# A change to a kernel

A Trainium2 kernel in Tile. Each change is traced through the code before it is run; then its result is given, and at the end why.

## The inputs

From the reference program:

~~~python
D_MODEL = 2048
BATCH = 1
SEQ = 256
DEPTH = 1
MIX_WIDTH = D_MODEL
POOL_WIDTH = MIX_WIDTH // 2
POOL_WINDOWS = (2, 4, 8, 16)
POOL_GROUP = POOL_WIDTH // len(POOL_WINDOWS)
ATTN_WIDTH = MIX_WIDTH - POOL_WIDTH
HEAD_DIM = 128
N_HEADS = ATTN_WIDTH // HEAD_DIM
DILATED_PATTERNS = ((128, 1), (512, 4), (2048, 16))
MAX_WINDOW = max(w for w, _ in DILATED_PATTERNS)
Q_BLOCK = 128
IN_WIDTH = POOL_WIDTH + 3 * ATTN_WIDTH
D_FF = 4 * D_MODEL
NORM_EPS = 1e-6
N_MEM = 256
D_MIX = D_MODEL
D_DELTA = D_MIX // 2
D_CONV = D_MIX - D_DELTA
DN_HEADS = 8
DN_HEAD_DIM = D_DELTA // DN_HEADS
DN_CONV_W = 4
DN_CHUNK = 64
CF_CONV_W = 31
XA_HEADS = 4
XA_HEAD_DIM = D_MODEL // XA_HEADS
D_FF_2 = 4 * D_MODEL
EPS = 1e-6
D_IN = 4 * D_DELTA + 2 * DN_HEADS + 2 * D_CONV
_drawn_inputs = setup_inputs
def setup_inputs(seed=0):
    out = dict(first_inputs(seed))
    for name, value in second_inputs(seed + 1).items():
        if name != "x":
            out[name + "_2"] = value
    return out
def setup_inputs(seed=0):
    import zlib
    import numpy as np
    out = dict(_drawn_inputs(seed))
    spreads = {}
    factors = {'norm_mix_g_2': 3.596,
     'dn_norm_g_2': 8.0,
     'cf_dw_b_2': 3.221,
     'cf_ln_g_2': 20.3,
     'cf_ln_b_2': 23.556,
     'norm_xa_g_2': 8.0,
     'norm_mem_g_2': 8.0,
     'norm_mlp_g_2': 12.62,
     'norm_final_g_2': 22.649}
    for name, (base, spread) in spreads.items():
        noise = np.random.default_rng([zlib.crc32(name.encode()), seed]).standard_normal(out[name].shape)
        drawn = base * np.exp(spread * noise) if base else spread * noise
        out[name] = __import__('jax').numpy.asarray(drawn.astype(out[name].dtype))
    for name, factor in factors.items():
        out[name] = (out[name] * factor).astype(out[name].dtype)
    return out
~~~

## The kernel

This version passes the check below.

~~~python
import math
from contextlib import ExitStack
import numpy as np
import concourse.bacc as bacc
import concourse.bass as bass
import concourse.tile as tile
from concourse import mybir
from concourse.bass_utils import run_bass_kernel_spmd
F32 = mybir.dt.float32
F32R = mybir.dt.float32r
I32 = mybir.dt.int32
AF = mybir.ActivationFunctionType
ALU = mybir.AluOpType
AX = mybir.AxisListType
D = 2048
T = 256
KT = D // 128
EPS = 1e-6
HEADS = 8
WINDOWS = (2, 4, 8, 16)
PATTERNS = ((128, 1), (512, 4), (2048, 16))
SLOPES = [2.0 ** (-8.0 * (h + 1) / HEADS) for h in range(HEADS)]
NEG = -1.0e30
NT = 10
NB = 7
NRAW = 4
MEM_LAG = 11
RSQRT_SEED = 0x5F3759DF
VEC_COLS = [
    ("g_mix", 16), ("pool_scale", 8), ("g_pool", 8), ("g_attn", 8), ("g_mlp", 16),
    ("g_fin", 16), ("g_mix2", 16), ("g_dn", 1), ("cf_b", 8), ("ln_g", 8), ("ln_b", 8),
    ("g_xa", 16), ("g_mem", 16), ("g_mlp2", 16), ("g_fin2", 16),
    ("dn_w", 96), ("cf_w", 248), ("a_log", 8), ("dt_bias", 8),
]
VEC_OFF = {}
_o = 0
for _n, _w in VEC_COLS:
    VEC_OFF[_n] = (_o, _w)
    _o += _w
NVEC = _o
CON_COLS = [
    ("ident", 128), ("dist", 384), ("logc", 384), ("tri", 128), ("mid", 128),
    ("after", 128), ("causal", 128), ("winv", 16),
]
CON_OFF = {}
_o = 0
for _n, _w in CON_COLS:
    CON_OFF[_n] = (_o, _w)
    _o += _w
NCON = _o
def shape_constants():
    p = np.arange(128)
    c = np.zeros((128, NCON), np.float32)
    def put(name, v):
        o, w = CON_OFF[name]
        c[:, o:o + w] = v
    put("ident", np.eye(128))
    d0 = p[:, None] - p[None, :]
    d1 = 128 + p[:, None] - np.arange(256)[None, :]
    d = np.concatenate([d0, d1], axis=1)
    cnt = sum(((d >= 0) & (d <= w) & (d % s == 0)).astype(int) for w, s in PATTERNS)
    put("dist", np.where(cnt > 0, d, 0))
    put("logc", np.where(cnt > 0, np.log(np.maximum(cnt, 1)), NEG))
    s, t = p[:, None], p[None, :]
    put("tri", s <= t)
    put("mid", ((s >= 64) & (s <= t)).astype(int) - ((s < 64) & (s > t)).astype(int))
    put("after", s > t)
    put("causal", np.where(s <= t, 0.0, NEG))
    put("winv", np.broadcast_to(1.0 / (np.arange(16) + 1.0), (128, 16)))
    return c
def build(ctx, tc, a):
    nc = tc.nc
    PSUM = bass.MemoryType.PSUM
    cp = ctx.enter_context(tc.tile_pool(name="cp", bufs=1))
    wp = ctx.enter_context(tc.tile_pool(name="wp", bufs=3))
    p2 = ctx.enter_context(tc.tile_pool(name="p2", bufs=57))
    tp = ctx.enter_context(tc.tile_pool(name="tp", bufs=3))
    mm = ctx.enter_context(tc.tile_pool(name="mm", bufs=4, space=PSUM))
    sm = ctx.enter_context(tc.tile_pool(name="sm", bufs=4, space=PSUM))
    dp = ctx.enter_context(tc.tile_pool(name="dp", bufs=1, space=bass.MemoryType.DRAM))
    vec = cp.tile([128, NVEC], F32, name="vec")
    con = cp.tile([128, NCON], F32, name="con")
    ones = cp.tile([128, 1], F32, name="ones")
    avg = cp.tile([128, 128], F32, name="avg")
    def V(name, i=None, n=1):
        o, w = VEC_OFF[name]
        if i is None:
            return vec[:, o:o + w]
        return vec[:, o + i:o + i + n]
    def C(name):
        o, w = CON_OFF[name]
        return con[:, o:o + w]
    ident = C("ident")
    def big(dt=F32, name="b"):
        return p2.tile([128, 512], dt, name=name, tag="p2")
    class Packed:
        def __init__(self, n, name):
            self.t = [big(F32, name) for _ in range((n + 1) // 2)]
        def __getitem__(self, i):
            return self.t[i // 2][:, (i % 2) * 256:(i % 2) * 256 + 256]
    def tmp(name="t", w=256, dt=F32):
        return tp.tile([128, w], dt, name=name, tag="t", bufs=NT)
    def bg(name, w=256):
        return tp.tile([128, w], F32, name=name, tag="bg", bufs=NB)
    def long(name):
        return tp.tile([128, 256], F32, name=name, tag="long", bufs=8)
    def tiny(w, tag="y", bufs=8):
        return tp.tile([128, w], F32, name=tag, tag=f"{tag}{w}", bufs=bufs)
    def psum(name="ps"):
        return sm.tile([128, 512], F32, name=name, tag="sm")
    def mul(out, x, y, eng=None):
        (eng or nc.vector).tensor_mul(out, x, y)
    def add(out, x, y, eng=None):
        (eng or nc.vector).tensor_add(out, x, y)
    def stt(out, x, s, y, op0, op1):
        nc.vector.scalar_tensor_tensor(out=out, in0=x, scalar=s, in1=y, op0=op0, op1=op1)
    share = {"every": 0, "n": 0}
    def wload(src, parts=1, hook=None):
        raw = wp.tile([128, 1024], F32, name="raw", tag="raw", bufs=NRAW)
        hi = wp.tile([128, 1024], F32R, name="wH", tag="wH", bufs=3)
        lo = wp.tile([128, 1024], F32R, name="wL", tag="wL", bufs=3)
        n = 1024 // parts
        for i in range(parts):
            c = slice(i * n, i * n + n)
            nc.sync.dma_start(out=raw[:, c], in_=src[:, c])
            if hook:
                hook()
            nc.scalar.copy(hi[:, c], raw[:, c])
            share["n"] += 1
            eng = nc.gpsimd if share["every"] and share["n"] % share["every"] == 0 else nc.vector
            eng.tensor_sub(lo[:, c], raw[:, c], hi[:, c].bitcast(F32))
        return hi, lo
    def split(src, scale=None, name="a"):
        t = big(F32R, name)
        if scale is None:
            nc.scalar.copy(t[:, :256], src)
            nc.vector.tensor_sub(t[:, 256:], src, t[:, :256].bitcast(F32))
        else:
            nc.scalar.activation(t[:, :256], src, AF.Copy, scale=scale)
            stt(t[:, 256:], src, scale, t[:, :256].bitcast(F32), ALU.mult, ALU.subtract)
        return t
    def halves(ps, p=128):
        c = tmp("c")
        nc.scalar.copy(c[:p], ps[:p, 256:])
        s = tmp("s")
        add(s[:p], ps[:p, :256], c[:p])
        return s
    class Queue:
        def __init__(self, width):
            self.width, self.todo, self.active = width, [], []
        def put(self, task):
            self.todo.append(task)
        def step(self):
            while self.todo and len(self.active) < self.width:
                if self.todo[0] is None:
                    if self.active:
                        break
                    self.todo.pop(0)
                    continue
                self.active.append(self.todo.pop(0))
            for g in list(self.active):
                if next(g, STOP) is STOP:
                    self.active.remove(g)
        def drain(self):
            while self.todo or self.active:
                self.step()
    STOP = object()
    queues = []
    def pump():
        for q in queues:
            q.step()
    def gemm_f(W, groups, at, evac, first=None, hook=None):
        nkg = len(at) // 8
        for group in groups:
            ps = {f: mm.tile([128, 512], F32, name="mm", tag="mm") for f in group}
            for kg in range(nkg):
                for f in group:
                    hi, lo = wload(W(f, kg), 4 if hook and f == group[0] and kg == 0 else 1, hook)
                    for k in range(8):
                        x = at[kg * 8 + k]
                        start = kg == 0 and k == 0
                        last = kg == nkg - 1 and k == 7
                        w = slice(k * 128, k * 128 + 128)
                        nc.tensor.matmul(ps[f], lhsT=hi[:, w], rhs=x, start=start, stop=False)
                        nc.tensor.matmul(ps[f][:, :256], lhsT=lo[:, w], rhs=x[:, :256],
                                         start=False, stop=last)
            if first:
                first()
            first = hook = None
            for f in group:
                evac(f, ps[f])
                pump()
    def gemm_t(W, ns, at, evac):
        for n in ns:
            ps = [mm.tile([128, 512], F32, name="mt", tag="mm") for _ in range(2)]
            for kg in range(8):
                hi, lo = wload(W(n, kg))
                for k in range(2):
                    x = at[kg * 2 + k]
                    first = kg == 0 and k == 0
                    last = kg == 7 and k == 1
                    w = slice(k * 512, k * 512 + 512)
                    for t in range(2):
                        xh = x[:, t * 128:t * 128 + 128]
                        xl = x[:, 256 + t * 128:256 + t * 128 + 128]
                        nc.tensor.matmul(ps[t], lhsT=xh, rhs=hi[:, w], start=first, stop=False)
                        nc.tensor.matmul(ps[t], lhsT=xh, rhs=lo[:, w], start=False, stop=False)
                        nc.tensor.matmul(ps[t], lhsT=xl, rhs=hi[:, w], start=False, stop=last)
                if kg % 2 == 1 and kg < 7:
                    pump()
            for t in range(2):
                evac(n, t, ps[t])
            pump()
    def rsqrt(v, w):
        r = tiny(w, "r")
        ri = r.bitcast(I32)
        nc.vector.tensor_scalar(out=ri, in0=v.bitcast(I32), scalar1=1, scalar2=None,
                                op0=ALU.logical_shift_right)
        nc.vector.tensor_scalar(out=ri, in0=ri, scalar1=-1, scalar2=RSQRT_SEED,
                                op0=ALU.mult, op1=ALU.add)
        h = tiny(w, "h")
        nc.vector.tensor_scalar(out=h, in0=v, scalar1=-0.5, scalar2=None, op0=ALU.mult)
        t = tiny(w, "t")
        for _ in range(3):
            mul(t, r, r)
            mul(t, t, h)
            stt(r, t, 1.5, r, ALU.add, ALU.mult)
        return r
    class Stat:
        def __init__(self):
            self.acc = long("acc")
            self.n = 0
        def add_sq(self, src, scale=1.0, eng=None):
            if self.n == 0:
                nc.scalar.activation(self.acc, src, AF.Square, scale=scale)
            else:
                q = bg("sq")
                nc.scalar.activation(q, src, AF.Square, scale=scale)
                add(self.acc, self.acc, q, eng or nc.gpsimd)
            self.n += 1
        def mean(self, n, eps=EPS):
            ps = psum()
            for t in range(2):
                nc.tensor.matmul(ps[:, t:t + 1], lhsT=self.acc[:, t * 128:t * 128 + 128], rhs=ones,
                                 start=True, stop=True)
            v = tiny(2, "v")
            nc.vector.tensor_scalar(out=v, in0=ps[:, :2], scalar1=1.0 / n, scalar2=eps,
                                    op0=ALU.mult, op1=ALU.add)
            return v
        def rstd(self, n):
            return rsqrt(self.mean(n), 2)
    def bcast(r):
        ps = psum()
        for t in range(2):
            nc.tensor.matmul(ps[:, t * 128:t * 128 + 128], lhsT=r[:, t:t + 1].to_broadcast([128, 128]),
                             rhs=ident, start=True, stop=True)
        b = long("rb")
        nc.scalar.copy(b, ps[:, :256])
        return b
    X = Packed(KT, "X")
    nc.sync.dma_start(out=vec[:, :16], in_=a["vec"][:, :16])
    nc.vector.memset(ones, 1.0)
    nc.vector.memset(avg, 1.0 / 1024.0)
    def load_x(i):
        nc.sync.dma_start(out=X.t[i], in_=a["xT"][:, i])
        for k in (2 * i, 2 * i + 1):
            at[k] = split(X[k], V("g_mix", k))
    def start_loads(n):
        if n == 0:
            load_x(1)
        elif n == 1:
            load_x(2)
        elif n == 2:
            load_x(3)
        elif n == 4:
            for i in range(4, 8):
                load_x(i)
        elif n == 6:
            nc.sync.dma_start(out=con, in_=a["con"])
            nc.sync.dma_start(out=vec[:, 16:], in_=a["vec"][:, 16:])
            load_pool()
    at = [None] * KT
    load_x(0)
    st = Stat()
    norm = {}
    def first_stats():
        for k in range(KT):
            st.add_sq(X[k], eng=nc.vector)
        norm["r"] = st.rstd(D)
        norm["b"] = bcast(norm["r"])
    pw = [big(F32, "pw") for _ in range(4)]
    def load_pool():
        for g in range(4):
            nc.sync.dma_start(out=pw[g], in_=a["pool_w"][:, g, :])
    stp = Stat()
    yp = Packed(8, "yp")
    dcur = []
    def evac_u(f, ps):
        s = halves(ps)
        u = big(F32, "u")
        nc.gpsimd.memset(u[:, :16], 0.0)
        mul(u[:, 16:272], s, norm["b"])
        cur = u
        g = f // 2
        for j in range(g + 1):
            sh = 1 << j
            nxt = big(F32, "us")
            lo = 2 * sh - 1
            add(nxt[:, lo:272], cur[:, lo:272], cur[:, lo - sh:272 - sh], nc.gpsimd)
            cur = nxt
        w = WINDOWS[g]
        d = tmp("d")
        stt(d, cur[:, 16:272], 1.0 / w, u[:, 16:272], ALU.mult, ALU.subtract)
        e = tiny(16, "e", 3)
        mul(e[:, :w], cur[:, 16:16 + w], C("winv")[:, :w])
        nc.vector.tensor_sub(d[:, :w], e[:, :w], u[:, 16:16 + w])
        dcur.append(d)
        if f % 2 == 1:
            for o in range(2):
                po = psum()
                for c in range(2):
                    nc.tensor.matmul(po[:, :256], lhsT=pw[g][:, c * 256 + o * 128:c * 256 + o * 128 + 128],
                                     rhs=dcur[c], start=c == 0, stop=c == 1)
                i = g * 2 + o
                nc.scalar.activation(yp[i], po[:, :256], AF.Copy, scale=V("pool_scale", i))
                stp.add_sq(yp[i])
            dcur.clear()
    count = iter(range(99))
    gemm_f(lambda f, kg: a["w_in_f"][f, kg], [[0, 1, 2, 3]] + [[f] for f in range(4, 8)], at, evac_u,
           first_stats, lambda: start_loads(next(count)))
    ymix = [None] * 16
    def norm_out(raw, gname, st, base):
        rb = bcast(st.rstd(1024))
        yield
        for i in range(8):
            y = bg("yn")
            stt(y, raw[i], V(gname, i), rb, ALU.mult, ALU.mult)
            ymix[base + i] = split(y)
            if i % 2:
                yield
    qk, pts = {}, {}
    ya = Packed(8, "ya")
    sta = Stat()
    attn_q = Queue(2)
    queues.append(attn_q)
    attn_q.put(norm_out(yp, "g_pool", stp, 0))
    def attention(h):
        q, k = qk[h][:, :256], qk[h][:, 256:]
        t = big(F32, "at")[:, :384]
        stt(t, C("dist"), -SLOPES[h], C("logc"), ALU.mult, ALU.add)
        ps = psum()
        nc.tensor.matmul(ps[:, :128], lhsT=q[:, :128], rhs=k[:, :128], start=True, stop=True)
        nc.tensor.matmul(ps[:, 128:384], lhsT=q[:, 128:], rhs=k, start=True, stop=True)
        stt(t, ps[:, :384], 128.0 ** -0.5, t, ALU.mult, ALU.add)
        m = tiny(2, "m")
        nc.vector.reduce_max(m[:, 0:1], t[:, :128], axis=AX.X)
        nc.vector.reduce_max(m[:, 1:2], t[:, 128:], axis=AX.X)
        nm = tiny(2, "nm")
        nc.vector.tensor_scalar(out=nm, in0=m, scalar1=-1.0, scalar2=None, op0=ALU.mult)
        l = tiny(2, "l")
        nc.scalar.activation(t[:, :128], t[:, :128], AF.Exp, bias=nm[:, 0:1], accum_out=l[:, 0:1])
        nc.scalar.activation(t[:, 128:], t[:, 128:], AF.Exp, bias=nm[:, 1:2], accum_out=l[:, 1:2])
        nc.vector.reciprocal(l, l)
        nc.scalar.activation(t[:, :128], t[:, :128], AF.Copy, scale=l[:, 0:1])
        nc.scalar.activation(t[:, 128:], t[:, 128:], AF.Copy, scale=l[:, 1:2])
        yield
        pt = psum()
        for j in range(3):
            nc.tensor.transpose(pt[:, j * 128:j * 128 + 128], t[:, j * 128:j * 128 + 128], ident)
        pts[h] = big(F32, "apt")
        nc.vector.tensor_copy(pts[h][:, :384], pt[:, :384])
    def attn_out(h, v):
        c = slice((h % 4) * 128, (h % 4) * 128 + 128)
        po = psum()
        nc.tensor.matmul(po[:, :256], lhsT=v[0][:, c], rhs=pts[h][:, :256], start=True, stop=False)
        nc.tensor.matmul(po[:, 128:256], lhsT=v[1][:, c], rhs=pts[h][:, 256:384], start=False, stop=True)
        nc.scalar.copy(ya[h], po[:, :256])
        sta.add_sq(ya[h])
    def evac_qk(f, ps):
        h, is_k = f % 8, f >= 16
        s = halves(ps)
        if not is_k:
            qk[h] = big(F32, "qk")
        o = 256 if is_k else 0
        mul(qk[h][:, o:o + 256], s, norm["b"])
        if is_k:
            attn_q.put(attention(h))
    order = [[f] for h in range(8) for f in (8 + h, 16 + h)]
    gemm_f(lambda f, kg: a["w_in_f"][f, kg], order, at, evac_qk)
    vt = [None, None]
    def evac_v(n, t, ps):
        vt[t] = big(F32, "v")
        nc.scalar.activation(vt[t], ps, AF.Copy, scale=norm["r"][:, t:t + 1])
        if t == 1:
            if n == 1:
                attn_q.drain()
            for h in range(4 * n, 4 * n + 4):
                attn_out(h, vt)
    gemm_t(lambda n, kg: a["w_in_t"][n, kg], range(2), at, evac_v)
    attn_q.put(norm_out(ya, "g_attn", sta, 8))
    attn_q.drain()
    SPLIT4 = [[0, 1, 2, 3]] + [[f] for f in range(4, 16)]
    ALLF = [[f] for f in range(16)]
    def residual(gain, rb=None, after=None):
        st = Stat()
        nxt = [None] * KT
        def evac(f, ps):
            s = halves(ps)
            if rb is not None:
                mul(s, s, rb)
            add(X[f], X[f], s)
            if gain is not None:
                nxt[f] = split(X[f], gain(f))
            st.add_sq(X[f])
            if after is not None:
                after(f)
        return evac, nxt, st
    ev, at, st = residual(lambda f: V("g_mlp", f))
    gemm_f(lambda f, kg: a["w_out_f"][f, kg], SPLIT4, ymix, ev)
    def mlp(w1, w2, at, st, gain, after=None, before=None):
        r = st.rstd(D)
        rr = tiny(2, "rr")
        mul(rr, r, r)
        rb = bcast(rr)
        for half in range(2):
            hid = []
            def evac_up(f, ps):
                s = halves(ps)
                q = tmp("t")
                stt(q, s, 0.0, s, ALU.max, ALU.mult)
                hid.append(split(q, name="h"))
            def evac_add(f, ps):
                s = halves(ps)
                mul(s, s, rb)
                add(X[f], X[f], s)
            gemm_f(lambda f, kg: a[w1][half * 32 + f, kg], [[f] for f in range(32)], at, evac_up)
            if half == 0:
                ev = evac_add
            else:
                ev, nxt, st2 = residual(gain, rb, after)
            if half == 1 and before:
                before()
            gemm_f(lambda f, kg: a[w2][f, half * 4 + kg], ALLF, hid, ev)
        return nxt, st2
    gg = cp.tile([128, 16], F32, name="gg")
    mul(gg, V("g_fin"), V("g_mix2"))
    stg = Stat()
    xs = dp.tile([8, 128, 512], F32, name="xs")
    def after_first(f):
        stg.add_sq(X[f], V("g_fin", f))
        if f % 2:
            nc.sync.dma_start(out=xs[f // 2], in_=X.t[f // 2])
    ba_w = {}
    def load_ba():
        w = long("wba")
        nc.sync.dma_start(out=w, in_=a["w_ba"])
        wb = ba_w["w"] = big(F32R, "wb").rearrange("p (k c) -> p k c", k=KT)
        w3 = w.rearrange("p (k c) -> p k c", k=KT)
        nc.scalar.copy(wb[:, :, 0:16], w3)
        nc.vector.tensor_sub(wb[:, :, 16:32], w3, wb[:, :, 0:16].bitcast(F32))
    at, st = mlp("w_up_f", "w_down_f", at, st, lambda f: gg[:, f:f + 1], after_first, load_ba)
    wb = ba_w["w"]
    r1 = st.rstd(D)
    m2 = stg.mean(D, 0.0)
    v2 = tiny(2, "v2")
    mul(v2, r1, r1)
    mul(v2, v2, m2)
    nc.vector.tensor_scalar(out=v2, in0=v2, scalar1=EPS, scalar2=None, op0=ALU.add)
    r2 = rsqrt(v2, 2)
    mul(r2, r2, r1)
    r1b = bcast(r1)
    cb = bcast(r2)
    half_w = cp.tile([128, 345], F32, name="half_w")
    o = VEC_OFF["dn_w"][0]
    nc.vector.tensor_scalar(out=half_w[:, :344], in0=vec[:, o:o + 344], scalar1=0.5, scalar2=None,
                            op0=ALU.mult)
    nc.vector.tensor_scalar(out=half_w[:, 344:345], in0=V("g_dn"), scalar1=0.5, scalar2=None,
                            op0=ALU.mult)
    hln = cp.tile([128, 16], F32, name="hln")
    o = VEC_OFF["ln_g"][0]
    nc.vector.tensor_scalar(out=hln, in0=vec[:, o:o + 16], scalar1=0.5, scalar2=None, op0=ALU.mult)
    def keep(name, w=16):
        return cp.tile([128, w], F32, name=name)
    def v28(x):
        return x.rearrange("p (t h) -> p t h", t=2)
    def ts(out, x, s1, s2, o0, o1=None):
        if o1 is None:
            nc.vector.tensor_scalar(out=out, in0=x, scalar1=s1, scalar2=None, op0=o0)
        else:
            nc.vector.tensor_scalar(out=out, in0=x, scalar1=s1, scalar2=s2, op0=o0, op1=o1)
    baT = long("baT")
    def project_ba():
        ps = mm.tile([128, 512], F32, name="mba", tag="mm")
        for k in range(KT):
            nc.tensor.matmul(ps[:16], lhsT=wb[:, k, 0:16], rhs=at[k], start=k == 0, stop=False)
            nc.tensor.matmul(ps[:16, :256], lhsT=wb[:, k, 16:32], rhs=at[k][:, :256], start=False,
                             stop=k == KT - 1)
        s = halves(ps, 16)
        mul(baT[:16], s[:16], cb[:16])
    beta, gmid, eg = keep("beta"), keep("gmid"), keep("eg", 32)
    Dt = [big(F32, "Dt") for _ in range(4)]
    def gates():
        ps = psum()
        for t in range(2):
            nc.tensor.transpose(ps[:, t * 16:t * 16 + 16], baT[:16, t * 128:t * 128 + 128], ident[:16, :16])
        ba = keep("ba", 32)
        nc.vector.tensor_copy(ba, ps[:, :32])
        b3 = ba.rearrange("p (t c) -> p t c", t=2)
        nc.scalar.activation(v28(beta), b3[:, :, 0:8], AF.Tanh, scale=0.5)
        ts(beta, beta, 0.5, 0.5, ALU.mult, ALU.add)
        y, e, z, z2, pl, gl = (keep(n) for n in ("y", "e", "z", "z2", "pl", "gl"))
        for t in range(2):
            add(y[:, t * 8:t * 8 + 8], b3[:, t, 8:16], V("dt_bias"))
        nc.scalar.activation(e, y, AF.Abs)
        nc.scalar.activation(e, e, AF.Exp, scale=-1.0)
        ts(z, e, 2.0, None, ALU.add)
        nc.vector.reciprocal(z, z)
        mul(z, z, e)
        mul(z2, z, z)
        ts(pl, z2, 1.0 / 17.0, 1.0 / 15.0, ALU.mult, ALU.add)
        for n in (13, 11, 9, 7, 5, 3, 1):
            mul(pl, pl, z2)
            ts(pl, pl, 1.0 / n, None, ALU.add)
        mul(pl, pl, z)
        ts(y, y, 0.0, None, ALU.max)
        stt(y, pl, 2.0, y, ALU.mult, ALU.add)
        ea = keep("ea", 8)
        nc.scalar.activation(ea, V("a_log"), AF.Exp)
        for t in range(2):
            stt(gl[:, t * 8:t * 8 + 8], y[:, t * 8:t * 8 + 8], -1.0, ea, ALU.mult, ALU.mult)
        yield
        ps = psum()
        nc.tensor.matmul(ps[:, 0:16], lhsT=C("mid"), rhs=gl, start=True, stop=True)
        nc.tensor.matmul(ps[:, 16:32], lhsT=C("tri"), rhs=gl, start=True, stop=True)
        nc.tensor.matmul(ps[:, 32:48], lhsT=C("after"), rhs=gl, start=True, stop=True)
        nc.vector.tensor_copy(gmid, ps[:, 0:16])
        nc.scalar.activation(eg, ps[:, 16:48], AF.Exp)
        for b in (0, 2, 1, 3):
            if b < 2:
                yield
            ps = psum()
            for j in range(4):
                u = b * 4 + j
                nc.tensor.matmul(ps[:, j * 128:j * 128 + 128],
                                 lhsT=gmid[:, u:u + 1].to_broadcast([128, 128]), rhs=ident,
                                 start=True, stop=True)
            for j in range(4):
                u = b * 4 + j
                c = slice(j * 128, j * 128 + 128)
                stt(Dt[b][:, c], ps[:, c], gmid[:, u:u + 1], C("causal"), ALU.subtract, ALU.add)
            nc.scalar.activation(Dt[b], Dt[b], AF.Exp)
    delta_q = Queue(3)
    queues.append(delta_q)
    X = Packed(KT, "X2")
    def reload_x():
        for f in range(16):
            if f % 2 == 0:
                nc.sync.dma_start(out=X.t[f // 2], in_=xs[f // 2])
            g = bg("xg")
            nc.scalar.activation(g, X[f], AF.Copy, scale=V("g_fin", f))
            mul(X[f], g, r1b, nc.gpsimd)
            if f % 4 == 3:
                yield
    kq, vT = {}, {}
    MT = [big(F32, "MT") for _ in range(4)]
    AT = [big(F32, "AT") for _ in range(4)]
    kd = [big(F32, "kd") for _ in range(2)]
    vtk = [big(F32, "vtk") for _ in range(4)]
    hs = [keep(f"hs{h}") for h in range(8)]
    def U(tiles, u):
        return tiles[u // 4][:, (u % 4) * 128:(u % 4) * 128 + 128]
    def unit(h, t):
        return t * 8 + h
    def prep(h):
        pv = psum()
        for t in range(2):
            nc.tensor.transpose(pv[:, t * 128:t * 128 + 128], vT[h][:, t * 128:t * 128 + 128], ident)
        ps = psum()
        for j in range(4):
            nc.tensor.transpose(ps[:, j * 128:j * 128 + 128], kq[h][:, j * 128:j * 128 + 128], ident)
        ss = tiny(4, "ss")
        for j in range(4):
            q = bg("sqt", 128)
            nc.scalar.activation(q, ps[:, j * 128:j * 128 + 128], AF.Square, accum_out=ss[:, j:j + 1])
        ts(ss, ss, EPS, None, ALU.add)
        r = rsqrt(ss, 4)
        H = hs[h]
        nc.vector.tensor_copy(H[:, 0:4], r)
        mul(H[:, 4:6], v28(beta)[:, :, h], r[:, 0:2])
        mul(H[:, 6:8], H[:, 4:6], r[:, 0:2])
        mul(H[:, 8:10], ss[:, 0:2], r[:, 0:2])
        mul(H[:, 10:11], r[:, 0:1], eg[:, 16 + h:17 + h])
        ts(H[:, 11:12], eg[:, 8 + h:9 + h], -1.0, None, ALU.mult)
        ts(H[:, 12:14], r[:, 2:4], 128.0 ** -0.5, None, ALU.mult)
        nc.scalar.activation(U(kd, h), ps[:, 0:128], AF.Copy, scale=H[:, 10:11])
        for t in range(2):
            nc.scalar.activation(U(vtk, unit(h, t)), pv[:, t * 128:t * 128 + 128], AF.Copy,
                                 scale=H[:, 8 + t:9 + t])
        yield
        sc = psum()
        view = kq[h].rearrange("p (j c) -> p j c", j=2)
        for t in range(2):
            nc.tensor.matmul(sc[:, t * 256:t * 256 + 256], lhsT=kq[h][:, t * 128:t * 128 + 128],
                             rhs=view[:, :, t * 128:t * 128 + 128], start=True, stop=True)
        for t in range(2):
            u = unit(h, t)
            stt(U(MT, u), sc[:, t * 256:t * 256 + 128], H[:, 6 + t:7 + t], U(Dt, u), ALU.mult, ALU.mult)
            stt(U(AT, u), sc[:, t * 256 + 128:t * 256 + 256], H[:, t:t + 1], U(Dt, u), ALU.mult, ALU.mult)
    def evac_qkv(f, ps):
        kind, h = f // 8, f % 8
        s = halves(ps)
        x = tmp("xc")
        mul(x, s, cb, nc.gpsimd)
        yv = tmp("yc")
        nc.scalar.activation(yv, x, AF.Copy, scale=half_w[:, f * 4 + 3:f * 4 + 4])
        for j in range(1, 4):
            stt(yv[:, j:], x[:, :256 - j], half_w[:, f * 4 + 3 - j:f * 4 + 4 - j], yv[:, j:],
                ALU.mult, ALU.add)
        th = tmp("th")
        nc.scalar.activation(th, yv, AF.Tanh)
        if kind == 0:
            kq[h] = big(F32, "kq")
            out = kq[h][:, 256:]
        elif kind == 1:
            out = kq[h][:, :256]
        else:
            out = vT[h] = tp.tile([128, 256], F32, name="vT", tag="vT", bufs=3)
        stt(out, th, 1.0, yv, ALU.add, ALU.mult)
        if kind == 2:
            delta_q.put(prep(h))
    order = [[j * 8 + h] for h in range(8) for j in range(3)]
    w_qkvz = lambda f, kg: a["w_qkvz_f"][f, kg]
    gemm_f(w_qkvz, order[:1], at, evac_qkv, project_ba)
    delta_q.put(gates())
    gemm_f(w_qkvz, order[1:], at, evac_qkv)
    XA = [big(F32, "XA") for _ in range(2)]
    XB = [big(F32, "XB") for _ in range(4)]
    ymix = [None] * 16
    zs = Packed(8, "zs")
    def invert():
        for x in XA + XB:
            nc.gpsimd.memset(x, 0.0)
        db = dp.tile([4, 16, 32, 32], F32, name="db")
        for i in range(4):
            for b in range(4):
                nc.sync.dma_start(
                    out=db[i, b * 4:b * 4 + 4].rearrange("u s c -> s u c"),
                    in_=MT[b].rearrange("p (u c) -> p u c", u=4)[32 * i:32 * i + 32, :, 32 * i:32 * i + 32])
        tb = tp.tile([64, 1024], F32, name="tb", tag="inv", bufs=2)
        nc.sync.dma_start(out=tb, in_=db.rearrange("i u s c -> (i u) (s c)"))
        xb = tp.tile([64, 1024], F32, name="xb", tag="inv", bufs=2)
        nc.gpsimd.memset(xb, 0.0)
        nc.gpsimd.memset(xb[:, 0:1024:33], 1.0)
        t3 = tb.rearrange("p (s c) -> p s c", s=32)
        x3 = xb.rearrange("p (c s) -> p c s", c=32)
        yield
        for j in range(31):
            n = 31 - j
            w = bg("fs")[:64]
            w3 = w[:, :n * (j + 1)].rearrange("p (i s) -> p i s", i=n)
            mul(w3, t3[:, j, j + 1:32].unsqueeze(2).to_broadcast([64, n, j + 1]),
                x3[:, j, 0:j + 1].unsqueeze(1).to_broadcast([64, n, j + 1]))
            nc.vector.tensor_sub(x3[:, j + 1:32, 0:j + 1], x3[:, j + 1:32, 0:j + 1], w3)
            if j % 16 == 15:
                yield
        dx = dp.tile([4, 16, 32, 32], F32, name="dx")
        nc.sync.dma_start(out=dx.rearrange("i u c s -> (i u) (c s)"), in_=xb)
        xav = [x.rearrange("p (u s) -> p u s", u=8) for x in XA]
        xbv = [x.rearrange("p (u s) -> p u s", u=4) for x in XB]
        for i in range(4):
            o = (i % 2) * 32
            for b in range(2):
                nc.sync.dma_start(out=xav[b][32 * i:32 * i + 32, :, o:o + 32],
                                    in_=dx[i, b * 8:b * 8 + 8].rearrange("u c s -> c u s"))
        for i in range(4):
            o = (i % 2) * 32
            for b in range(4):
                nc.vector.transpose(xbv[b][32 * i:32 * i + 32, :, 32 * i:32 * i + 32],
                                    xav[b // 2][32 * i:32 * i + 32, (b % 2) * 4:(b % 2) * 4 + 4, o:o + 32])
        yield
        pairs = ((0, 32), (64, 96))
        mtv = [x.rearrange("p (u c) -> p u c", u=4) for x in MT]
        xa = [xav[b // 2][:, (b % 2) * 4:(b % 2) * 4 + 4, :] for b in range(4)]
        Ps = [None] * 4
        for b in range(4):
            p1 = psum()
            for l, g in pairs:
                for u in range(4):
                    nc.tensor.matmul(p1[g:g + 32, u * 32:u * 32 + 32], lhsT=mtv[b][l:l + 32, u, g:g + 32],
                                     rhs=xa[b][l:l + 32, u, 0:32], start=True, stop=True)
            Ps[b] = bg("ip")
            for l, g in pairs:
                nc.scalar.copy(Ps[b][g:g + 32, :128], p1[g:g + 32, :128])
        yield
        for b in range(4):
            pp, P, xt = psum(), Ps[b], xbv[b]
            for l, g in pairs:
                for u in range(4):
                    c = slice(u * 32, u * 32 + 32)
                    nc.tensor.matmul(pp[g:g + 32, c], lhsT=xt[g:g + 32, u, g:g + 32], rhs=P[g:g + 32, c],
                                     start=True, stop=True)
                    c2 = slice(128 + u * 32, 128 + u * 32 + 32)
                    nc.tensor.matmul(pp[l:l + 32, c2], lhsT=P[g:g + 32, c], rhs=xt[g:g + 32, u, g:g + 32],
                                     start=True, stop=True)
            pv = pp.rearrange("p (x u c) -> p x u c", x=4, u=4)
            for l, g in pairs:
                ts(xa[b][g:g + 32, :, 0:32], pv[g:g + 32, 0], -1.0, None, ALU.mult)
                ts(xt[l:l + 32, :, g:g + 32], pv[l:l + 32, 1], -1.0, None, ALU.mult)
        yield
        for b in range(4):
            p3 = psum()
            for u in range(4):
                nc.tensor.matmul(p3[64:128, u * 64:u * 64 + 64], lhsT=mtv[b][0:64, u, 64:128],
                                 rhs=xa[b][0:64, u, 0:64], start=True, stop=True)
            Ps[b] = bg("ip")
            nc.scalar.copy(Ps[b][64:128], p3[64:128, :256])
        yield
        for b in range(4):
            p4 = psum()
            for u in range(4):
                nc.tensor.matmul(p4[0:64, u * 64:u * 64 + 64], lhsT=Ps[b][64:128, u * 64:u * 64 + 64],
                                 rhs=xbv[b][64:128, u, 64:128], start=True, stop=True)
            ts(xbv[b][0:64, :, 64:128], p4[0:64, :256].rearrange("p (u c) -> p u c", u=4), -1.0, None,
               ALU.mult)
    def chain(h):
        u0, u1 = unit(h, 0), unit(h, 1)
        H = hs[h]
        ps = psum()
        nc.tensor.matmul(ps[:, :128], lhsT=U(XB, u0), rhs=U(vtk, u0), start=True, stop=True)
        W = big(F32, "W")
        U0, S, ot = W[:, 0:128], W[:, 128:256], W[:, 256:512]
        R, U1 = U0, S
        nc.scalar.activation(U0, ps[:, :128], AF.Copy, scale=H[:, 4:5])
        yield
        s1 = psum()
        nc.tensor.matmul(s1[:, :128], lhsT=U(kd, h), rhs=U0, start=True, stop=True)
        nc.tensor.matmul(s1[:, 128:256], lhsT=U(AT, u0), rhs=U0, start=True, stop=True)
        nc.vector.tensor_copy(S, s1[:, :128])
        nc.scalar.copy(ot[:, :128], s1[:, 128:256])
        yield
        zq = psum()
        nc.tensor.matmul(zq[:, :128], lhsT=kq[h][:, 128:256], rhs=S, start=True, stop=True)
        nc.tensor.matmul(zq[:, 128:256], lhsT=kq[h][:, 384:512], rhs=S, start=True, stop=True)
        stt(R, zq[:, :128], H[:, 11:12], U(vtk, u1), ALU.mult, ALU.add)
        nc.scalar.activation(ot[:, 128:], zq[:, 128:256], AF.Copy, scale=eg[:, u1:u1 + 1])
        yield
        ps = psum()
        nc.tensor.matmul(ps[:, :128], lhsT=U(XB, u1), rhs=R, start=True, stop=True)
        nc.scalar.activation(U1, ps[:, :128], AF.Copy, scale=H[:, 5:6])
        yield
        o = psum()
        nc.tensor.matmul(o[:, :128], lhsT=U(AT, u1), rhs=U1, start=True, stop=True)
        add(ot[:, 128:], o[:, :128], ot[:, 128:])
        so = tiny(2, "so")
        for t in range(2):
            q = bg("sqt", 128)
            nc.scalar.activation(q, ot[:, t * 128:t * 128 + 128], AF.Square, accum_out=so[:, t:t + 1])
        rq = H[:, 12:14]
        mul(so, so, rq)
        mul(so, so, rq)
        ts(so, so, 1.0 / 128.0, EPS, ALU.mult, ALU.add)
        F = rsqrt(so, 2)
        mul(F, F, rq)
        for t in range(2):
            ts(ot[:, t * 128:t * 128 + 128], ot[:, t * 128:t * 128 + 128], F[:, t:t + 1], None, ALU.mult)
        yield
        pt = psum()
        for t in range(2):
            nc.tensor.transpose(pt[:, t * 128:t * 128 + 128], ot[:, t * 128:t * 128 + 128], ident)
        yo = bg("yo")
        stt(yo, pt[:, :256], half_w[:, 344:345], zs[h], ALU.mult, ALU.mult)
        ymix[h] = split(yo)
    def evac_z(f, ps):
        s = halves(ps)
        x = tmp("xc")
        mul(x, s, cb, nc.gpsimd)
        th = tmp("th")
        nc.scalar.activation(th, x, AF.Tanh, scale=0.5)
        stt(zs[f - 24], th, 1.0, x, ALU.add, ALU.mult)
    delta_q.drain()
    delta_q.width = 1
    delta_q.put(invert())
    gemm_f(lambda f, kg: a["w_qkvz_f"][f, kg], [[f] for f in range(24, 32)], at, evac_z)
    gemm_at = at
    cy, cin = Packed(8, "cy"), Packed(8, "cin")
    lsum = long("lsum")
    stl = Stat()
    conv_q = Queue(1)
    queues.append(conv_q)
    def conv(i):
        x, y = cin[i], cy[i]
        w = lambda j: half_w[:, 96 + i * 31 + 30 - j:96 + i * 31 + 30 - j + 1]
        nc.scalar.activation(y, x, AF.Identity, scale=w(0), bias=V("cf_b", i))
        z = tp.tile([128, 256], F32, name="cz", tag="cz", bufs=2)
        nc.gpsimd.memset(z[:, :1], 0.0)
        nc.scalar.activation(z[:, 1:], x[:, :255], AF.Copy, scale=w(1))
        k = 2
        for step in range(5):
            for n in range(6 if step < 4 else 5):
                if n % 2 == 0 and n < 5 and k < 30:
                    p = bg("cp")
                    nc.scalar.activation(p[:, k:], x[:, :256 - k], AF.Copy, scale=w(k))
                    add(z[:, k:], z[:, k:], p[:, k:], nc.gpsimd)
                else:
                    stt(y[:, k:], x[:, :256 - k], w(k), y[:, k:], ALU.mult, ALU.add)
                k += 1
            yield
        assert k == 31
        add(y, y, z)
        if i == 0:
            nc.gpsimd.tensor_copy(lsum, y)
        else:
            add(lsum, lsum, y, nc.gpsimd)
    def layer_norm():
        ps = psum()
        nc.tensor.matmul(ps[:, :256], lhsT=avg, rhs=lsum, start=True, stop=True)
        mu = long("mu")
        nc.scalar.copy(mu, ps[:, :256])
        for i in range(8):
            nc.gpsimd.tensor_sub(cy[i], cy[i], mu)
            stl.add_sq(cy[i])
            if i % 2:
                yield
        yield
        lb = bcast(stl.rstd(1024))
        for i in range(8):
            yv = bg("yc")
            mul(yv, cy[i], lb, nc.gpsimd)
            w = bg("xc")
            nc.scalar.activation(w, yv, AF.Identity, scale=hln[:, i:i + 1], bias=hln[:, 8 + i:9 + i])
            th = bg("th")
            nc.scalar.activation(th, w, AF.Tanh)
            q = bg("t")
            stt(q, th, 1.0, w, ALU.add, ALU.mult)
            ymix[8 + i] = split(q)
            if i % 2:
                yield
    def evac_glu(f, ps):
        i = f % 8
        s = halves(ps)
        if f < 8:
            mul(cin[i], s, cb)
            return
        x = tmp("xc")
        mul(x, s, cb, nc.gpsimd)
        th = tmp("th")
        nc.scalar.activation(th, x, AF.Tanh, scale=0.5)
        stt(cin[i], th, 1.0, cin[i], ALU.add, ALU.mult)
        conv_q.put(conv(i))
    mt = [None] * 16
    stm = Stat()
    def mem_prep():
        for _ in range(MEM_LAG):
            yield
        for c in range(8):
            raw = big(F32, "mraw")
            nc.sync.dma_start(out=raw, in_=a["memT"][:, c * 512:c * 512 + 512])
            for j in range(2):
                src = raw[:, j * 256:j * 256 + 256]
                mt[c * 2 + j] = split(src, V("g_mem", c * 2 + j))
                stm.add_sq(src)
            if c % 2:
                yield
    delta_q.drain()
    delta_q.width = 4
    for h in range(8):
        delta_q.put(chain(h))
    xq = Queue(1)
    queues.append(xq)
    xq.put(mem_prep())
    share["every"] = 4
    gemm_f(lambda f, kg: a["w_glu_f"][f, kg], [[f] for i in range(8) for f in (i, 8 + i)], at, evac_glu)
    delta_q.drain()
    xq.drain()
    xq.put(reload_x())
    conv_q.put(None)
    conv_q.put(layer_norm())
    conv_q.width = 2
    rm = stm.rstd(D)
    rmb = bcast(rm)
    vm = [[None] * 4 for _ in range(2)]
    def evac_vm(n, t, ps):
        vm[t][n] = big(F32, "vm")
        nc.scalar.activation(vm[t][n], ps, AF.Copy, scale=rm[:, t:t + 1])
    gemm_t(lambda n, kg: a["xa_wv_t"][n, kg], range(4), mt, evac_vm)
    km = Packed(16, "km")
    def evac_km(f, ps):
        s = halves(ps)
        mul(km[f], s, rmb)
    gemm_f(lambda f, kg: a["xa_wk_f"][f, kg], ALLF, mt, evac_km)
    conv_q.drain()
    xq.drain()
    share["every"] = 0
    ev, at, st = residual(lambda f: V("g_xa", f))
    gemm_f(lambda f, kg: a["w_out2_f"][f, kg], SPLIT4, ymix, ev)
    rx = st.rstd(D)
    sx = tiny(2, "sx")
    ts(sx, rx, 512.0 ** -0.5, None, ALU.mult)
    nsx = tiny(2, "nsx")
    ts(nsx, sx, -1.0, None, ALU.mult)
    qx = {}
    xa_q = Queue(2)
    queues.append(xa_q)
    xo = [None] * 16
    def xattn(h):
        p = big(F32, "xp")
        for t in range(2):
            ps = psum()
            for j in range(4):
                nc.tensor.matmul(ps[:, :256], lhsT=qx[4 * h + j][:, t * 128:t * 128 + 128], rhs=km[4 * h + j],
                                 start=j == 0, stop=j == 3)
            m = tiny(1, "xm")
            nc.vector.reduce_max(m, ps[:, :256], axis=AX.X)
            mul(m, m, nsx[:, t:t + 1])
            l = tiny(1, "xl")
            pt_ = p[:, t * 256:t * 256 + 256]
            nc.scalar.activation(pt_, ps[:, :256], AF.Exp, scale=sx[:, t:t + 1], bias=m, accum_out=l)
            nc.vector.reciprocal(l, l)
            ts(pt_, pt_, l, None, ALU.mult)
            yield
        pp = psum()
        for t in range(2):
            for m_ in range(2):
                nc.tensor.transpose(pp[:, m_ * 256 + t * 128:m_ * 256 + t * 128 + 128],
                                    p[:, t * 256 + m_ * 128:t * 256 + m_ * 128 + 128], ident)
        pT = big(F32, "xpT")
        nc.vector.tensor_copy(pT, pp)
        yield
        for j in range(4):
            po = psum()
            for m_ in range(2):
                nc.tensor.matmul(po[:, :256], lhsT=vm[m_][h][:, j * 128:j * 128 + 128],
                                 rhs=pT[:, m_ * 256:m_ * 256 + 256], start=m_ == 0, stop=m_ == 1)
            xo[4 * h + j] = split(po[:, :256])
    def evac_q(f, ps):
        c = tmp("c")
        nc.scalar.copy(c, ps[:, 256:])
        if f % 2 == 0:
            qx[f] = big(F32, "qx")
            qx[f + 1] = qx[f][:, 256:]
            qx[f] = qx[f][:, :256]
        add(qx[f], ps[:, :256], c)
        if f % 4 == 3:
            xa_q.put(xattn(f // 4))
    gemm_f(lambda f, kg: a["xa_wq_f"][f, kg], ALLF, at, evac_q)
    xa_q.drain()
    ev, at, st = residual(lambda f: V("g_mlp2", f))
    gemm_f(lambda f, kg: a["xa_wo_f"][f, kg], SPLIT4, xo, ev)
    xg = [big(F32, "xg") for _ in range(8)]
    def after_last(f):
        nc.scalar.activation(xg[f // 2][:, (f % 2) * 256:(f % 2) * 256 + 256], X[f], AF.Copy,
                             scale=V("g_fin2", f))
    _, st = mlp("mlp1_f", "mlp2_f", at, st, None, after_last)
    rb = bcast(st.rstd(D))
    for i in range(8):
        o = xg[i].rearrange("p (f t) -> p f t", f=2)
        eng = nc.gpsimd if i in (2, 5) else nc.vector
        mul(o, o, rb.unsqueeze(1).to_broadcast([128, 2, 256]), eng)
        (nc.sync, nc.scalar)[i % 2].dma_start(out=a["out"][:, 2 * i:2 * i + 2, :], in_=o)
def tile_f(w):
    k, f = w.shape
    return np.ascontiguousarray(
        w.reshape(k // 1024, 8, 128, f // 128, 128).transpose(3, 0, 2, 1, 4)).reshape(
            f // 128, k // 1024, 128, 1024)
def tile_t(w):
    k, f = w.shape
    return np.ascontiguousarray(
        w.reshape(k // 256, 2, 128, f // 512, 512).transpose(3, 0, 2, 1, 4)).reshape(
            f // 512, k // 256, 128, 1024)
def feat(x):
    n = x.shape[1] // 128
    return np.ascontiguousarray(x.T.reshape(n, 128, x.shape[0]).transpose(1, 0, 2))
def arrange(i):
    i = {k: np.asarray(v) for k, v in i.items()}
    col = lambda v: np.ascontiguousarray(v.reshape(-1, 128).T)
    rep = lambda v: np.broadcast_to(v.reshape(1, -1), (128, v.size))
    taps = lambda w: w.reshape(w.shape[0], -1, 128).transpose(2, 1, 0).reshape(128, -1)
    parts = {
        "g_mix": col(i["norm_mix_g"]), "pool_scale": col(i["pool_scale"]),
        "g_pool": col(i["pool_out_norm_g"]), "g_attn": col(i["attn_out_norm_g"]),
        "g_mlp": col(i["norm_mlp_g"]), "g_fin": col(i["norm_final_g"]),
        "g_mix2": col(i["norm_mix_g_2"]), "g_dn": col(i["dn_norm_g_2"]),
        "cf_b": col(i["cf_dw_b_2"]), "ln_g": col(i["cf_ln_g_2"]), "ln_b": col(i["cf_ln_b_2"]),
        "g_xa": col(i["norm_xa_g_2"]), "g_mem": col(i["norm_mem_g_2"]),
        "g_mlp2": col(i["norm_mlp_g_2"]), "g_fin2": col(i["norm_final_g_2"]),
        "dn_w": taps(i["dn_conv_w_2"][0]), "cf_w": taps(i["cf_dw_w_2"][0]),
        "a_log": rep(i["dn_a_log_2"]), "dt_bias": rep(i["dn_dt_bias_2"]),
    }
    w_in, w_in2 = i["w_in"][0], i["w_in_2"][0]
    return {
        "xT": feat(i["x"][0]).reshape(128, 8, 512),
        "memT": feat(i["mem_2"][0]).reshape(128, KT * T),
        "vec": np.ascontiguousarray(np.concatenate([parts[n] for n, _ in VEC_COLS], axis=1)),
        "con": shape_constants(),
        "pool_w": np.ascontiguousarray(
            i["pool_w"][0].reshape(4, 2, 128, 256).transpose(2, 0, 1, 3)).reshape(128, 4, 512),
        "w_in_f": tile_f(w_in[:, :3072]), "w_in_t": tile_t(w_in[:, 3072:]),
        "w_out_f": tile_f(i["w_out"][0]),
        "w_up_f": tile_f(i["w_up"][0]), "w_down_f": tile_f(i["w_down"][0]),
        "w_qkvz_f": tile_f(w_in2[:, :4096]),
        "w_ba": np.ascontiguousarray(
            w_in2[:, 4096:4112].reshape(KT, 128, 16).transpose(1, 0, 2)).reshape(128, 256),
        "w_glu_f": tile_f(w_in2[:, 4112:]),
        "w_out2_f": tile_f(i["w_out_2"][0]),
        "xa_wq_f": tile_f(i["xa_wq_2"][0]), "xa_wk_f": tile_f(i["xa_wk_2"][0]),
        "xa_wv_t": tile_t(i["xa_wv_2"][0]), "xa_wo_f": tile_f(i["xa_wo_2"][0]),
        "mlp1_f": tile_f(i["mlp_w1_2"][0]), "mlp2_f": tile_f(i["mlp_w2_2"][0]),
    }
def kernel(**inputs):
    arrays = arrange(inputs)
    nc = bacc.Bacc("TRN2", target_bir_lowering=False, num_devices=1)
    aps = {n: nc.dram_tensor(n, v.shape, mybir.dt.from_np(v.dtype), kind="ExternalInput").ap()
           for n, v in arrays.items()}
    aps["out"] = nc.dram_tensor("out", (128, KT, T), F32, kind="ExternalOutput").ap()
    with tile.TileContext(nc, schedule_with_timeline_sim=True) as tc:
        with ExitStack() as ctx:
            build(ctx, tc, aps)
    r = run_bass_kernel_spmd(nc, [arrays], core_ids=[0])
    o = r.results[0]["out"]
    return np.ascontiguousarray(o.transpose(1, 0, 2).reshape(D, T).T).reshape(1, T, D)
~~~

## The check

Each version is built for the chip and then run in the instruction-level simulator with its race detector on. The run must end, and the outputs must be finite and agree with the reference within bounds. A version can fail by a data race, a semaphore race, a deadlock, NaN or inf, wrong values, a read of memory that it has not written, or a refusal by the build. The simulator fills memory that was never written with NaN and refuses most reads of bytes that still belong to an earlier tile. Tile gives a tile its slot at its first write; tiles of one tag take their slots in the order in which the code first writes them, while other ready work may be reordered; a deadlock over slots is found when the kernel is built. The race detector takes semaphore waits and drains, with what follows from them, as order. Queue order serves between TensorE's matmuls and transposes, except in the row-tile case below; on another engine it does not order a compute instruction's write after an earlier compute instruction's read, whatever the distance. It also counts as data races, when nothing orders them, two engines on one PSUM bank and 32-partition quadrant, reads included; two matmuls from different row tiles of one tiling mode into one bank and quadrant; and two Pool instructions in which different Q7 cores both read or both write the same 16 partitions, the cores being counted from each operand's start partition. A wait on an engine's compute instruction covers its earlier compute instructions. Most reads of SBUF or PSUM bytes last written under another tensor's name are refused, padding included.

## Change 1, to the kernel above

~~~diff
--- before.py
+++ after.py
@@ -146,8 +146,8 @@
         add(s[:p], ps[:p, :256], c[:p])
         return s
     class Queue:
-        def __init__(self, width):
-            self.width, self.todo, self.active = width, [], []
+        def __init__(self, width, order=1):
+            self.width, self.order, self.todo, self.active = width, order, [], []
         def put(self, task):
             self.todo.append(task)
         def step(self):
@@ -158,7 +158,7 @@
                     self.todo.pop(0)
                     continue
                 self.active.append(self.todo.pop(0))
-            for g in list(self.active):
+            for g in list(self.active)[::self.order]:
                 if next(g, STOP) is STOP:
                     self.active.remove(g)
         def drain(self):
@@ -231,12 +231,13 @@
             self.acc = long("acc")
             self.n = 0
         def add_sq(self, src, scale=1.0, eng=None):
+            eng = eng or (nc.gpsimd if self.n % 2 else nc.vector)
             if self.n == 0:
                 nc.scalar.activation(self.acc, src, AF.Square, scale=scale)
             else:
                 q = bg("sq")
                 nc.scalar.activation(q, src, AF.Square, scale=scale)
-                add(self.acc, self.acc, q, eng or nc.gpsimd)
+                add(self.acc, self.acc, q, eng)
             self.n += 1
         def mean(self, n, eps=EPS):
             ps = psum()
@@ -341,9 +342,11 @@
     qk, pts = {}, {}
     ya = Packed(8, "ya")
     sta = Stat()
-    attn_q = Queue(2)
+    attn_q = Queue(2, -1)
     queues.append(attn_q)
-    attn_q.put(norm_out(yp, "g_pool", stp, 0))
+    pool_q = Queue(1)
+    queues.append(pool_q)
+    pool_q.put(norm_out(yp, "g_pool", stp, 0))
     def attention(h):
         q, k = qk[h][:, :256], qk[h][:, 256:]
         t = big(F32, "at")[:, :384]
@@ -899,7 +902,7 @@
     nsx = tiny(2, "nsx")
     ts(nsx, sx, -1.0, None, ALU.mult)
     qx = {}
-    xa_q = Queue(2)
+    xa_q = Queue(2, -1)
     queues.append(xa_q)
     xo = [None] * 16
     def xattn(h):
~~~

### Trace

1. The hunks, in order.
 - `Queue.__init__` gains `order=1`. It holds Python state only.
 - `step` iterates `list(self.active)[::self.order]`, which changes the order in which generators emit code.
 - `add_sq` sets `eng = eng or (nc.gpsimd if self.n % 2 else nc.vector)`. It touches `acc` (tag "long") and `q` (tag "bg").
 - `attn_q = Queue(2, -1)`, and a new `pool_q = Queue(1)` carries `norm_out(yp, "g_pool", stp, 0)`. This touches `ymix[0..7]`, tags "p2", "bg", "long" and "sm", and the small tiles.
 - `xa_q = Queue(2, -1)` touches the emission order of `xattn`.

2. Queue mechanics. `[::1]` gives the same list as before for every queue left at its default. `[::-1]` gives a reversed copy, so `self.active.remove(g)` during the loop cannot skip an entry. The pop of `todo` and the `None` barrier are untouched. Mechanically this is sound.

3. Is the pool normalisation complete before `ymix` is consumed, given that nothing drains `pool_q`? `norm_out` emits `bcast(st.rstd(1024))` on its first step and yields. It then yields after i=1, 3, 5 and 7, and ends on the sixth step. The queue is appended before `gemm_f(..., order, at, evac_qk)`, whose order has 16 groups of one f, and each evacuation is followed by `pump()`. Trip 1 (f=8) runs the rstd and bcast. Trip 2 (f=16) writes `ymix[0]` and `ymix[1]`. Trip 5 (f=10) writes `ymix[6]` and `ymix[7]`. Trip 6 ends the generator. Ten pumps remain, then those of `gemm_t`. The reader is `gemm_f(... a["w_out_f"] ..., SPLIT4, ymix, ev)`, much later. The later rebinding `ymix = [None] * 16` also comes after the generator has ended. Six steps against sixteen pumps closes this.

4. Inputs of `norm_out(yp, ...)`: `stp` and `yp` receive their last writes in `evac_u` at f=7, in the preceding `gemm_f`. The first pump that reaches `pool_q` is at f=8 of the next one. Stat order is therefore unchanged: eight `add_sq` calls, then the mean.

5. Attention order. `attention(h)` has one yield, so it needs two steps. Head 0 is put at the f=16 evacuation and steps in the pump of that trip. The f=9 trip gives its second step and removes it. Head 1 is put at f=17. A middle head, 4, is put at f=20 and ends at f=13. Head 7 is put at f=23, and its second step falls in the first `gemm_t` pump (kg=1), before `evac_v`. With the pool work in its own queue, no two entries of `attn_q` are active together, so the reversal changes nothing there. What does change is that attention now emits before the pool step within a pump; previously `norm_out` was first.

6. Does `evac_v` find `pts`? At n=0 it reads `pts[0..3]`, all written during the qk phase. At n=1 `attn_q.drain()` runs first, and `pts[4..7]` exist. Afterwards `attn_q.put(norm_out(ya, "g_attn", sta, 8))` is alone in the queue and is drained explicitly, so `ymix[8..15]` are filled.

7. Can the changed interleaving use up a tag?
 - "p2", 57 slots: late in the qk phase X holds 8, `at` 16, `ymix` 8 and `pts` up to 8. `yp` (4) is live only until trip 5, and `qk` plus the attention temporary add about three. That is about 43 at most. In the v phase, `vt` (2, or 4 while halves overlap) and `ya` (4) bring 40 to about 48. The final `norm_out` adds eight when `vt`, `pts` and `at` have no later accessor. This stays below 57.
 - "bg", 7 slots: `yn` is written and read within one step, and nothing in "bg" crosses a yield here.
 - "sm", 4 banks: `attention` finishes with `ps` before its yield and opens `pt` after it. `norm_out` opens the mean bank and then the bcast bank, each evacuated in the same step. No bank is held for a later emission.
 - "long", 8 slots: `norm["b"]`, the `stp` and `sta` accumulators and one or two `rb` tiles are live, at most five.
 None of these forms a cycle in slot order.

8. Small tiles: `attention` uses "m2", "nm2" and "l2"; `rsqrt` uses "r2", "h2" and "t2"; the mean uses "v2". Those sets are disjoint. Each has 8 slots, and only `norm["r"]` stays live long in "r2". Reordering by one pump cannot exhaust them.

9. The alternating accumulator. At n=0 ScalarE writes `acc`. At n=1 Pool adds, at n=2 VectorE adds, and at n=3 Pool adds again. For KT=16 the last call, n=15, is on Pool; for eight entries the last, n=7, is on Pool. The explicit `eng=nc.vector` of `first_stats` survives because of `eng or`. Is the handoff between engines ordered? Each `add(self.acc, self.acc, q, eng)` names tiles, so n=2 has a read-after-write dependency on n=1, and n=3 has one on n=2. Tile tracks read-after-write, write-after-read and write-after-write and emits the semaphores. The `q` slot is reused only after its reading add releases it, whichever engine reads it. The TensorE read in `mean` depends on the last add.

10. Legality of the new VectorE add: `acc` and `q` are both `[128,256]` F32 in SBUF, full width from partition 0. The Trainium skill's VectorE page ties the hang to two SBUF inputs that start in different quadrants; both start in quadrant 0 here. Even where the source carries a `V("g_fin", f)` scale, only the ScalarE Square sees it. Pool still touches no PSUM, as the Trainium skill's PSUM page requires. Successive Pool adds to `acc` give each core the same 16 partitions, so no two cores meet.

11. Values: every square is still added exactly once and in the same order, in fp32. An engine change cannot move the result beyond the bounds.

12. `xa_q` reversal. `xattn` has yields at t=0, at t=1 and after `pT`, so it ends on its fourth step. It is put at f=3, 7, 11 and 15. Head 0 steps at f=3, 4, 5 and 6 and is removed. Head 1 starts at f=7. Head 3 steps once at f=15 and finishes in `xa_q.drain()`. Active length never exceeds one, so the reversed slice is identical, and slot order for "xp", "xpT" and `xo` in "p2" is as before.

13. Weighing up: no fault was found. The riskiest new access is the cross-engine in-place add on `acc`, closed by the tracked dependency between consecutive `add(self.acc, self.acc, q, eng)` lines. The undrained `pool_q` is next, closed by six steps against sixteen pumps. The forecast is that the version should pass.

Verdict before the run: it passes the check (chance of passing: 95 in 100).

### Result

The version passed the check.

## Why change 1 passed

A near version read memory that it had not written, or went out of bounds:

~~~text
RuntimeError: Attempt to read data for sbuf tensor eg_9912 (id: 1782) accessed memory that's uninitialized
~~~

From that version to this one:

~~~diff
--- before.py
+++ after.py
@@ -147,6 +147,6 @@
         return s
     class Queue:
-        def __init__(self, width):
-            self.width, self.todo, self.active = width, [], []
+        def __init__(self, width, order=1):
+            self.width, self.order, self.todo, self.active = width, order, [], []
         def put(self, task):
             self.todo.append(task)
@@ -159,5 +159,5 @@
                     continue
                 self.active.append(self.todo.pop(0))
-            for g in reversed(list(self.active)):
+            for g in list(self.active)[::self.order]:
                 if next(g, STOP) is STOP:
                     self.active.remove(g)
@@ -343,5 +343,5 @@
     ya = Packed(8, "ya")
     sta = Stat()
-    attn_q = Queue(2)
+    attn_q = Queue(2, -1)
     queues.append(attn_q)
     pool_q = Queue(1)
@@ -903,5 +903,5 @@
     ts(nsx, sx, -1.0, None, ALU.mult)
     qx = {}
-    xa_q = Queue(2)
+    xa_q = Queue(2, -1)
     queues.append(xa_q)
     xo = [None] * 16
~~~

The fragile place is `delta_q`, which this change leaves at `order=1`. `gates()` is put before `gemm_f(w_qkvz, order[1:], ...)` and yields before it writes `eg`. Its first step falls at f=8. At f=16 `evac_qkv` puts `prep(0)`, and one pump then steps both. Forward order emits the second step of `gates()`, with `nc.scalar.activation(eg, ps[:, 16:48], AF.Exp)`, before `prep(0)` emits `mul(H[:, 10:11], r[:, 0:1], eg[:, 16 + h:17 + h])`.

The near version used `reversed(list(self.active))` for every queue. In that same pump `prep(0)` was emitted first and read an `eg` that nothing had written. The message names `eg_9912` as uninitialized; that this `mul` is the first such read is likely, since the message names no instruction. The rule comes from the check: a version can fail by a read of memory that it has not written, and here the dependency that Tile tracks for this read of `eg` cannot point to a write emitted later.

At the next pump, f=1, `Dt[0]` and `Dt[2]` depend on the same order. `[::self.order]` with the default 1 keeps it right. `Queue(2, -1)` goes only to `attn_q` and `xa_q`, where no two entries are ever active together: attention ends on its second step and the next head comes two pumps later; `xattn` ends on its fourth and the next comes four later.

The trace in hindsight. The forecast was right. Step 2 decided it by noting that default queues keep the same list, with steps 5 and 12 showing by count that the two reversed queues hold one entry at a time. The recounts hold: six steps against sixteen pumps for `norm_out`, two steps per attention head, four per `xattn`. The trace did not say why the default matters: `gates()` and `prep(0)` share a pump in `delta_q`, and `eg` hangs on their order. It ranked the `acc` handoff as riskiest instead. The pass settles for the check the slot estimates of steps 7 and 8, which were approximate, and the alternating adds of step 9; the chip was not run.

To carry over. When a change alters the order in which a queue steps its generators, find for each queue the pumps where two entries are active, and check that every tile passed between them is still written in code before it is read.
